# A change to a kernel

A Trainium2 kernel in raw Bass. Each change is traced through the code before it is run; then its result is given, and at the end why.

## The inputs

From the reference program:

~~~python
D_MODEL = 1024
BATCH = 1
SEQ = 512
DEPTH = 1
GRID_W = 64
CTX_LEN = 256
MIX_WIDTH = D_MODEL // 2
HEAD_DIM = 64
GQA_HEADS = MIX_WIDTH // HEAD_DIM
GQA_KV_HEADS = GQA_HEADS // 4
NA_HEADS = MIX_WIDTH // HEAD_DIM
NA_WIN_ROWS = 8
NA_WIN_COLS = 16
FOURIER_WIDTH = MIX_WIDTH
FOURIER_GROUPS = 4
FOURIER_GROUP_DIM = FOURIER_WIDTH // FOURIER_GROUPS
CONV_WIDTH = MIX_WIDTH
CONV_KERNEL = 31
N_BRANCHES = 4
N_EXPERTS = 16
N_EXPERT_GROUPS = 4
EXPERTS_PER_GROUP = N_EXPERTS // N_EXPERT_GROUPS
TOP_K = 2
EXPERT_FF = D_MODEL // 2
Q_BLOCK = 128
ROPE_THETA = 10000.0
EPS = 1e-6
ATTN_SCALE = HEAD_DIM ** -0.5
GQA_Q_WIDTH = GQA_HEADS * HEAD_DIM
GQA_KV_WIDTH = GQA_KV_HEADS * HEAD_DIM
NA_WIDTH = NA_HEADS * HEAD_DIM
PROJ_SIZES = (GQA_Q_WIDTH, GQA_KV_WIDTH, GQA_KV_WIDTH, NA_WIDTH, NA_WIDTH, NA_WIDTH,
              FOURIER_WIDTH, 2 * CONV_WIDTH, N_BRANCHES * D_MODEL)
PROJ_SPLITS = tuple(int(v) for v in np.cumsum(PROJ_SIZES)[:-1])
DEPTH_2 = 2
RET_HEADS = 4
def setup_inputs(seed=0):
    out = dict(first_inputs(seed))
    for name, value in second_inputs(seed + 1).items():
        if name != "x":
            out[name + "_2"] = value
    return out
def setup_inputs(seed=0):
    import zlib
    import numpy as np
    out = dict(_drawn_inputs(seed))
    spreads = {}
    factors = {'norm1_g': 3.274,
     'q_norm_g': 8.0,
     'k_norm_g': 8.0,
     'na_rpb': 8.0,
     'conv_b': 3.572,
     'conv_norm_g': 5.69,
     'attn_norm_w_2': 2.677,
     'ret_norm_w_2': 6.888,
     'dsa_kv_norm_w_2': 8.0,
     'final_norm_w_2': 2.669}
    for name, (base, spread) in spreads.items():
        noise = np.random.default_rng([zlib.crc32(name.encode()), seed]).standard_normal(out[name].shape)
        drawn = base * np.exp(spread * noise) if base else spread * noise
        out[name] = jnp.asarray(drawn.astype(out[name].dtype))
    for name, factor in factors.items():
        out[name] = (out[name] * factor).astype(out[name].dtype)
    return out
~~~

## The kernel

This version passes the check below. Parts that the changes do not touch are left out, as marked.

~~~python
from contextlib import ExitStack
import concourse.bass as bass
from concourse import mybir
import numpy as np
F32 = mybir.dt.float32
F32R = mybir.dt.float32r
I32 = mybir.dt.int32
ALU = mybir.AluOpType
ACT = mybir.ActivationFunctionType
AX = mybir.AxisListType
P = 128
D = 1024
S = 512
C = 256
HD = 64
NK = D // P
NT = S // P
# ... lines 18 to 20 left out
SCALE = HD ** -0.5
# ... lines 22 to 26 left out
NEXP = 16
# ... lines 28 to 33 left out
WIN = 127
# ... lines 35 to 42 left out
class Tally:
# ... lines 44 to 46 left out
    def at(self, name, k=1):
        v = self.n.get(name, 0) + k
        for i, adds in self.frames:
            if adds.get(name, 0):
                v = i * adds[name] + v
        return v
    def next(self, name, k=1):
        v = self.at(name, k)
        self.skip(name, k)
        return v
    def skip(self, name, k=1):
        self.n[name] = self.n.get(name, 0) + k
# ... lines 59 to 61 left out
        before = dict(self.n)
# ... lines 63 to 87 left out
def program(nc, t, out, turns, only_first=False):
    ctx = ExitStack()
    with ctx:
        def sb(name, shape, dt=F32):
            return ctx.enter_context(nc.sbuf_tensor(name, shape, dt))
        def flat(ap):
            return ap.rearrange("p a b -> p (a b)")
        sems = Sems(nc, ctx)
        X = sb("X", [P, NT, D])
        BIG = sb("BIG", [P, NT * D])
        hH, hL = sb("hH", [P, NK, S], F32R), sb("hL", [P, NK, S], F32R)
# ... lines 99 to 105 left out
        F = sb("F", [P, 2, 512])
# ... lines 107 to 111 left out
        VT = sb("VT", [P, V_ALL])
        MODP = sb("MODP", [P, 52, 2])
        MOD = MODP[:, 4:52, :]
        CF = sb("CF", [P, 2, NK, 2])
        CW = sb("CW", [P, 4, 32])
        AF = sb("AF", [P, 4, NK])
        IDN = sb("IDN", [P, P])
# ... lines 119 to 124 left out
        SM = sb("SM", [P, 4, 32])
# ... lines 126 to 131 left out
        BK = [BKP[:, i * 512:(i + 1) * 512] for i in range(4)]
        SC = ctx.enter_context(nc.psum_tensor("SCP", [P, 1024], F32))
        TP = ctx.enter_context(nc.psum_tensor("TPP", [P, 1024], F32))
        OB = [BK[0][:, 0:HD], BK[1][:, 0:HD]]
        OT = [BK[0][s * HD:(s + 1) * HD, :] for s in range(2)]
        SCS = [SC[:, :], BKP[:, 1024:2048]]
# ... lines 138 to 142 left out
        rpb_d = nc.dram_tensor("rpb_scratch", (8 * 15, 64, WIN), F32).ap()
        xg_d = nc.dram_tensor("xg_scratch", (NTILE * SLOTS, D), F32).ap()
        y_d = nc.dram_tensor("y_scratch", (NTILE * SLOTS, D), F32).ap()
        XN = BIG[:].rearrange("p (t d) -> p t d", t=NT)
        BV = BIG[:].rearrange("p (k s) -> p k s", k=NK)
# ... lines 148 to 154 left out
        SB = [AT[:, 2 * KEYS:3 * KEYS], flat(W[1][:, 2:4, :])[:, 0:KEYS]]
# ... lines 156 to 172 left out
        CVM, CVR, CVW = AT[:, 0:512], AT[:, 512:1024], AT[:, 1152:1664]
# ... lines 174 to 182 left out
        CU, CT = G[:, 0:4, :], G[:, 4:8, :]
# ... lines 184 to 191 left out
        IX = [SEL[:, tt, 0:(tt + 1) * P] for tt in range(NT)]
# ... lines 193 to 208 left out
        YT = [XN[:, 2 + b, :] for b in range(2)]
# ... lines 210 to 221 left out
        BANKS = [f"bank_free{j}" for j in range(4)]
        @block.sync
        def _(sp):
            T = Tally(sp, turns, "sp", {})
            slot = [0]
            def unit(src, n=UN):
# ... lines 228 to 230 left out
                sp.dma_start(W[s][:, :, 0:n], src.rearrange("(k p) n -> p k n", p=P)).then_inc(sems[f"w_landed{s}"], 16)
# ... lines 232 to 234 left out
            def load(dst, src, name):
                sp.dma_start(dst, src).then_inc(sems[name], 16)
# ... lines 237 to 280 left out
            sp.wait_ge(sems["norm_tr"], T.next("norm_tr", NK))
# ... lines 282 to 336 left out
            def retention_heads():
# ... lines 338 to 342 left out
                for s in range(2):
                    sp.wait_ge(sems[f"st_written{s}"], T.at(f"st_written{s}", stored(STORES_2, s, "sv" if s else "sqk")))
# ... lines 345 to 360 left out
            for s in range(2):
                sp.wait_ge(sems[f"st_written{s}"], T.at(f"st_written{s}", stored(STORES_1, s, "nv" if s else "kv")))
# ... lines 363 to 365 left out
            sp.wait_ge(sems["rpb_stored"], T.at("rpb_stored", 16 * 8))
            def na_bias(h, s):
                if isinstance(h, int) and h == 0:
                    sp.wait_ge(sems["xg_zeroed"], T.next("xg_zeroed", 16 * NTILE))
                for rr in range(2):
                    src = bass.AP(rpb_d.tensor, h * (15 * 64 * WIN) + ((1 - rr) * 64 * WIN + 63),
# ... lines 372 to 401 left out
            def experts_weights():
# ... lines 403 to 412 left out
                for m, (n, p) in enumerate(UNITS):
# ... lines 414 to 420 left out
                    if p < 4:
                        src = pick(t["w_expert_gu"][0], e)[p * 256:(p + 1) * 256, :]
                    else:
                        src = pick(t["w_expert_down"][0], e)[(p - 4) * 256:(p - 3) * 256, :]
# ... lines 425 to 470 left out
            for i in range(NT):
                sp.wait_ge(sems["out_ready"], T.next("out_ready"))
                sp.dma_start(out[0, i * P:(i + 1) * P, :], XN[:, i, :]).then_inc(sems["out_written"], 16)
            sp.wait_ge(sems["out_written"], T.next("out_written", 16 * NT))
        @block.gpsimd
        def _(pool):
# ... lines 477 to 483 left out
            def store(seq, name, dmas):
# ... lines 485 to 488 left out
                for dst, src in dmas:
                    pool.dma_start(dst, src).then_inc(sems[f"st_written{s}"], 16)
# ... lines 491 to 521 left out
            for i in range(NT):
                pool.wait_ge(sems["h2_ready"], i + 1)
                for k in range(2):
                    pool.indirect_dma_start(xg_d, bass.IndirectOffsetOnAxis(ap=SLOT[:, 2 * i + k:2 * i + k + 1], axis=0),
                                            XN[:, i, :], None).then_inc(sems["xg_written"], 16)
# ... lines 527 to 549 left out
        def _(pe):
            T = Tally(pe, turns, "pe", {"w_lo": 2})
            slot = [0]
            h, cx, aa = (hH[:], hL[:]), (cH, cL), (aH[:], aL[:])
            def unit(act, k0, form, n, start, stop, nj=4, ready=None):
# ... lines 555 to 559 left out
                for j in range(nj):
                    if start:
                        pe.wait_ge(sems[BANKS[j]], T.at(BANKS[j]))
# ... lines 563 to 575 left out
                if start:
                    for b in BANKS:
                        T.skip(b)
# ... lines 579 to 581 left out
            def turn(name, src, nt, nk):
                for k in range(nk):
                    if k >= 2:
                        pe.wait_ge(sems[name + "_free"], T.next(name + "_free"))
                    for i in range(nt):
                        c0 = (k % 2) * 512 + i * P
# ... lines 588 to 593 stand in the diff
            for j in range(4):
                mm = pe.transpose(TP[:, 128 + j * 32:128 + j * 32 + NTAP], CWR[:, j * P:(j + 1) * P],
                                  IDN[0:NTAP, 0:NTAP])
            mm.then_inc(sems["vec_tr"], 1)
            pe.wait_ge(sems["cs_val"], T.next("cs_val"))
            def mod_column(i):
                pe.wait_ge(sems["bank_free0"], T.next("bank_free0"))
                pe.wait_ge(sems["mod_out"], i)
                for j in range(4):
                    mm = pe.transpose(TP[:, j * 2:j * 2 + 2], F[0:2, 0, j * P:(j + 1) * P], IDN[0:2, 0:2])
                mm.then_inc(sems["mod_col"], 1)
            pe.wait_ge(sems["bank_free0"], T.next("bank_free0"))
            for m in range(2 * NMOD):
                pe.wait_ge(sems[f"w_landed{m % 4}"], T.next(f"w_landed{m % 4}", 16))
                if m % 2 == 0 and m > 0:
                    pe.wait_ge(sems["bank_free0"], T.at("bank_free0"))
# ... lines 610 to 616 left out
            T.skip("bank_free0", -1)
            pe.wait_ge(sems["mod_out"], NMOD)
            pe.wait_ge(sems["norm_xn"], T.next("norm_xn", NC))
            turn("norm", cols_of(CTN), NC, NK)
            pe.wait_ge(sems["norm_xn"], T.next("norm_xn", NT))
            turn("norm", cols_of(XN), NT, NK)
            blk(cx, "T", 256, 2, "norm_lo")
            blk(cx, "F")
            pe.wait_ge(sems["tm_ready"], T.next("tm_ready"))
            turn("sink", cols_of(TM), NC, 1)
            blk(cx, "T", UN, 2)
            blk(h, "T", ready="norm_lo")
# ... lines 629 to 668 left out
            def attend(count, loads, keys, PTB, read, beside=None):
                chunks = lambda n: range(0, keys(n % NT), 512)
                def scores(n):
# ... lines 672 to 675 left out
                    for c0 in range(0, nk, 512):
                        c1 = min(nk, c0 + 512)
                        dst = SCS[n % 2][:, c0:c1]
# ... lines 679 to 714 left out
                for b in BANKS:
                    pe.wait_ge(sems[b], T.at(b))
# ... lines 717 to 762 left out
            pe.wait_ge(sems["norm_xn"], T.next("norm_xn", NT))
            turn("norm", cols_of(XN), NT, NK)
            pe.wait_ge(sems["norm_lo"], T.next("norm_lo", NK))
# ... lines 766 to 781 left out
            def experts():
# ... lines 783 to 796 left out
                def unit_of(m, n, p):
# ... lines 798 to 803 left out
                    for kk in range(2):
                        for hf in range(2):
                            dst = BK[2 * (n % 2) + hf] if up else SC[:, hf * 512:(hf + 1) * 512]
                            c = slice(hf * 512, (hf + 1) * 512)
                            pe.matmul(dst, ah[:, k0 + kk, :], wh[:, kk, c], start=k0 + kk == 0, stop=False,
                                      skip_group_check=True)
                            pe.matmul(dst, ah[:, k0 + kk, :], wl[:, kk, c], start=False, stop=False, skip_group_check=True)
                            mm = pe.matmul(dst, al[:, k0 + kk, :], wh[:, kk, c], start=False, stop=k0 + kk == last,
                                           skip_group_check=True)
                    mm.then_inc(sems["gemm_done"], 4)
                for b in BANKS:
                    pe.wait_ge(sems[b], T.at(b))
# ... lines 816 to 831 left out
                    if p == 2 and n + 1 < NTILE:
                        if n > 0:
                            pe.wait_ge(sems["a_lo"], n)
                        x_turn(n + 1, 1)
                pe.wait_ge(sems["y_evac"], NTILE)
# ... lines 837 to 843 stand in the diff
                turn("sink", cols_of(TM), NT, 4)
                blk(h, "T", 384)
                blk(h, "F")
                pe.wait_ge(sems["tm_ready"], T.next("tm_ready"))
                turn("sink", cols_of(TM), NT, 3)
# ... lines 849 to 852 left out
                for i in range(NT):
                    mm = pe.matmul(TP[:, i * 256:(i + 1) * 256], CKT[:, i * P:(i + 1) * P], UVW,
# ... lines 855 to 858 left out
                turn("sink", cols_of(TM), NT, 1)
# ... lines 860 to 875 left out
                def ret(i):
                    for s in range(2):
                        pe.wait_ge(sems[f"head_landed{s}"], T.next(f"head_landed{s}", 64))
                        for kt in range(NT):
                            if kt >= 2:
                                pe.wait_ge(sems["ret_d"], T.next("ret_d"))
                            bank = SC if kt % 2 == 0 else TP
# ... lines 883 to 892 left out
                        pe.wait_ge(sems["ret_oe"], T.next("ret_oe"))
                for b in BANKS[:2]:
                    pe.wait_ge(sems[b], T.at(b))
                pe.sem_inc(sems["paused"], 1)
# ... lines 897 to 908 stand in the diff
                    unit(aa, 0, "T", UN, True, True)
                chunk(0, "norm_lo")
                pe.sem_inc(sems["paused"], 1)
                T.loop(FF // UN - 1, chunk)
# ... lines 913 to 915 left out
        def _(act):
# ... lines 917 to 919 left out
            def hi():
# ... lines 921 to 924 left out
                act.activation(WH[s][:], W[s][:], ACT.Copy).then_inc(sems["w_hi"], 1)
            def unit(evac=None, more=True):
                if more:
                    hi()
                T.skip("gemm_done:out", 4)
                if evac is not None:
                    T.skip("gemm_done:out", -4)
                    evac()
                    T.skip("gemm_done:out", 4)
            def blk(evac=None, more=True):
                unit()
                unit(evac, more)
                for b in BANKS:
                    T.skip(b)
            def out(j, nj=4):
                act.wait_ge(sems["gemm_done"], T.at("gemm_done:out", (j + 1) * (4 // nj)))
            def copies(dst, cols=UN, nj=4, ready=None):
                def go():
                    for j in range(nj):
                        out(j, nj)
                        act.activation(dst(j), BK[j][:, 0:cols], ACT.Copy).then_inc(sems[BANKS[j]], 1)
                    for j in range(nj, 4):
                        act.sem_inc(sems[BANKS[j]], 1)
                    if ready:
                        act.wait_ge(sems[BANKS[nj - 1]], T.at(BANKS[nj - 1]))
# ... lines 950 to 958 left out
            def sink(name, nk, dst, w=S):
                for k in range(nk):
                    act.wait_ge(sems[name + "_tr"], T.next(name + "_tr"))
                    act.activation(dst(k), TP[:, (k % 2) * 512:(k % 2) * 512 + w], ACT.Copy).then_inc(
                        sems[name + "_free"], 1)
                act.wait_ge(sems[name + "_free"], T.next(name + "_free", nk))
            def split(name, nk, dst, w=S):
# ... lines 966 to 971 stand in the diff
                        act.wait_ge(sems[ready], T.next(ready))
                    act.activation((CTN if nt == NC else XN)[:, i, :], src(i), ACT.Square, accum_out=SM[:, 0, i:i + 1]).then_inc(
                        sems[name + "_ss"], 1)
                    act.wait_ge(sems[name + "_ss"], T.next(name + "_ss"))
# ... lines 976 to 978 left out
            act.activation(WRH[:], WR, ACT.Copy).then_inc(sems["wr_hi"], 1)
            act.wait_ge(sems["x_landed"], T.next("x_landed", 16 * (NT + NC)))
            squares("norm", lambda i: CTX[i], NC)
            act.wait_ge(sems["norm_rd"], T.next("norm_rd"))
            squares("norm", lambda i: X[:, i, :], NT)
            act.wait_ge(sems["norm_rd"], T.next("norm_rd"))
            for i in range(NMOD):
                act.wait_ge(sems["mod_used"], 2 * i + 2)
                act.activation(F[0:2, 0, :], BK[0][0:2, :], ACT.Copy).then_inc(sems["bank_free0"], 1)
                T.skip("bank_free0")
            for b in range(4):
                T.skip(f"w_landed{b}", 8 * NMOD)
            hi()
            act.wait_ge(sems["mod_out"], NMOD)
            split("norm", NK, cH, C)
            split("norm", NK, hH[:])
# ... lines 995 to 998 left out
            def kv_sink(nt, ready):
                vt = flat(ST[0][:, 2:4, :]).rearrange("p (t c) -> p t c", t=8)
                sink("sink", 1, lambda k: ST[0][:, 0, 0:nt * P], nt * P)
                act.activation(vt[:, 0:nt, :], TM[:, 0:nt, P:256], ACT.Copy).then_inc(sems["act_self"], 1)
# ... lines 1003 to 1022 left out
            for g in range(4):
                act.wait_ge(sems["fo_a"], T.next("fo_a"))
                act.activation(flat(F[:]), SC[:], ACT.Copy).then_inc(sems["fo_cp"], 1)
                act.wait_ge(sems["fo_b"], T.next("fo_b"))
                act.activation(ST[0][:, g, :], TP[:, 0:512], ACT.Copy).then_inc(sems["fo_o"], 1)
# ... lines 1028 to 1035 left out
            def gate_hi(u, q):
# ... lines 1037 to 1039 left out
                act.activation(GWH[u][:, c], GWS[u][:, c], ACT.Copy).then_inc(sems["gt_hi"], 1)
# ... lines 1041 to 1049 left out
            def attend(count, keys, biased, PTB, beside=None, final=False):
                def rounded(s):
                    act.wait_ge(sems[f"qk_landed{s}"], T.next(f"qk_landed{s}", 64))
                    act.activation(QX[s], QS[s][:], ACT.Copy)
                    act.activation(KX[s][:, 0:keys(NT - 1)], KS[s][:, 0:keys(NT - 1)], ACT.Copy).then_inc(sems["head_hi"], 1)
                def exponential(n):
                    nk = keys(n % NT)
                    act.wait_ge(sems["head_nm"], T.next("head_nm"))
                    src = SB[n % 2] if biased else SCS[n % 2]
                    act.activation(PR[n % 2][:, 0:nk], src[:, 0:nk], ACT.Exp, bias=NM[:, n % 2:n % 2 + 1],
                                   scale=SCALE,
                                   accum_out=DEN[:, n % 2:n % 2 + 1]).then_inc(sems["head_exp"], 1)
                def body(last, first=False):
                    for n in range(2 * NT):
# ... lines 1064 to 1072 left out
                        for c, c0 in enumerate(range(0, keys(tt), 512)):
# ... lines 1074 to 1076 left out
                            act.activation(PTB[s][c][:, 0:(c1 - c0) // P, tt * P:(tt + 1) * P],
                                           TP[:, bank:bank + c1 - c0].rearrange("p (k q) -> p k q", q=P),
                                           ACT.Copy).then_inc(sems["head_ptc"], 1)
# ... lines 1080 to 1098 left out
            def y_hi(i):
# ... lines 1100 to 1104 left out
                act.activation(YH[i], YS[i], ACT.Copy).then_inc(sems["yb_hi"], 1)
# ... lines 1106 to 1120 left out
            def spread(name):
                act.wait_ge(sems[name + "_pe"], T.next(name + "_pe"))
                act.activation(GB, SC[:], ACT.Copy).then_inc(sems[name + "_gb"], 1)
            spread("g1")
            for k in range(NK):
                act.wait_ge(sems["m_go"], T.next("m_go")) if k == 0 else None
                act.activation(hH[:, k, :], BV[:, k, :], ACT.Copy).then_inc(sems["norm_hi"], 1)
            blk()
            act.wait_ge(sems["bc_pe"], T.next("bc_pe"))
            act.activation(A2B, SC[:], ACT.Copy).then_inc(sems["bc_gb"], 1)
            act.wait_ge(sems["bc_pe"], T.next("bc_pe"))
            act.activation(B2B, TP[:], ACT.Copy).then_inc(sems["bc_gb"], 1)
            blk()
            act.wait_ge(sems["bc_pe"], T.next("bc_pe"))
            act.activation(G2B, SC[:], ACT.Copy).then_inc(sems["bc_gb"], 1)
# ... lines 1136 to 1139 left out
            act.activation(LG, TP[0:NEXP, 0:S], ACT.Copy).then_inc(sems["rt_act"], 1)
            act.wait_ge(sems["rt_pe"], T.next("rt_pe"))
            act.activation(RT(0), TP[:, 512:576].rearrange("p (t e) -> p t e", t=NT), ACT.Sigmoid).then_inc(sems["rt_act"], 1)
            s0 = 1 - slot[0]
            def experts():
# ... lines 1145 to 1148 left out
                def hi_of(m):
                    at = [s0, 1 - s0, 2, 3][m % 4]
                    act.wait_ge(sems[f"w_landed{at}"], T.next(f"w_landed{at}", 16))
# ... lines 1152 to 1155 left out
                    act.activation(ring_h(m, s0), ring_w(m, s0), ACT.Copy).then_inc(sems["w_hi"], 1)
                def x_hi(n, half):
                    act.wait_ge(sems["x_tr"], 2 * n + half + 1)
                    act.activation(xtH[n % 2][:, half * 4:half * 4 + 4, :],
                                   TP[:, (1 - half) * 512:(2 - half) * 512].rearrange("p (k q) -> p k q", k=4),
                                   ACT.Copy).then_inc(sems["x_hi"], 1)
                def y_out(n):
# ... lines 1163 to 1165 left out
                    for hf in range(2):
                        ins = act.activation(YT[n % 2][:, hf * 512:(hf + 1) * 512], SC[:, hf * 512:(hf + 1) * 512], ACT.Copy)
                    ins.then_inc(sems["y_evac"], 1)
# ... lines 1169 to 1171 left out
                for n, p in STEPS:
# ... lines 1173 to 1177 left out
                    if p == 1 and n > 0:
                        act.wait_ge(sems["a_tr"], n)
                        act.activation(atH, TP[:, 0:512].rearrange("p (k q) -> p k q", k=UK), ACT.Copy).then_inc(sems["a_hi"], 1)
# ... lines 1181 to 1187 left out
            slot[0] = s0
            squares("norm", lambda i: X[:, i, :], NT, "x3")
            act.wait_ge(sems["norm_rd"], T.next("norm_rd"))
            def layer(l):
# ... lines 1192 to 1198 stand in the diff
                    for j in range(4):
                        out(j)
                        act.activation(ST[1][:, j, 0:256], BK[j][:, 0:256], ACT.Copy)
                        act.activation(SG[:, j, :], BK[j][:, 256:512], ACT.Sigmoid).then_inc(sems["sg_sig"], 1)
# ... lines 1203 to 1212 left out
                def index_kw():
                    for j in range(4):
                        out(j)
                        act.activation(TM[:, j, 0:64], BK[j][:, 0:64], ACT.Copy)
                        act.activation(TM[:, j, 64:128], BK[j][:, 0:64], ACT.Copy)
                        act.activation(WIX[:, j, :], BK[j][:, 64:72], ACT.Copy,
                                       scale=8 ** -0.5 * 64 ** -0.5).then_inc(sems[BANKS[j]], 1)
                    act.wait_ge(sems[BANKS[3]], T.at(BANKS[3]))
# ... lines 1221 to 1224 left out
                act.activation(ST[0][:, 2:4, :], SC[:].rearrange("p (k s) -> p k s", k=2), ACT.Copy)
                act.activation(ST[1][:, :, 0:256], TP[:].rearrange("p (t c) -> p t c", t=NT), ACT.Copy).then_inc(
# ... lines 1227 to 1245 left out
                blk(copies(lambda j: ST[1][:, j, :], UN, 4, "st_filled1"))
                begin2("dv")
                blk(copies(lambda j: ST[0][:, j, :], UN, 4, "st_filled0"), False)
                act.wait_ge(sems["sel_done"], T.next("sel_done"))
# ... lines 1250 to 1261 stand in the diff
                            if j < 4:
                                out(j)
                                act.activation(G[:, j, :], BK[j], ACT.Relu).then_inc(sems["e_sig"], 1)
                            if j:
                                act.wait_ge(sems[BANKS[j - 1]], T.at(BANKS[j - 1]))
                                act.activation(aH[:, j - 1, :], F[:, (j - 1) % 2, :], ACT.Copy).then_inc(sems["hid_hi"], 1)
# ... lines 1268 to 1279 left out
            if not only_first:
                for s in range(2):
                    act.wait_ge(sems[f"st_written{s}"], T.next(f"st_written{s}", held[s]))
                    T.skip(f"st_written{s}", -16 * [k for n, b, k in STORES_2 if b == s][-1])
                    held[s] = 16 * [k for n, b, k in STORES_2 if b == s][-1]
                T.loop(2, layer)
                squares("norm", lambda i: X[:, i, :], NT, "x4")
        @block.vector
        def _(v):
# ... lines 1289 to 1293 left out
            def link(ins):
                ins.then_inc(sems[link_sem], 1)
                v.wait_ge(sems[link_sem], T.next(link_sem))
            def lo():
# ... lines 1298 to 1300 left out
                v.tensor_tensor(WL[s][:], W[s][:], WH[s][:].bitcast(F32), ALU.subtract).then_inc(sems["w_lo"], 1)
# ... lines 1302 to 1312 left out
            def skip_banks():
                for b in BANKS:
                    T.skip(b)
            def out(j):
                v.wait_ge(sems["gemm_done"], T.at("gemm_done:out", j + 1))
# ... lines 1318 to 1328 left out
            def normed(name, src, dst, nt):
                stats(src, name, nt, D)
                for i in range(nt):
                    v.tensor_scalar(dst[:, i, :], src(i), SM[:, 2, i:i + 1], None, ALU.mult).then_inc(sems[name + "_xn"], 1)
                v.wait_ge(sems[name + "_xn"], T.next(name + "_xn", nt))
            def split(name, nk, H, L, scale, bias=None, w=S):
                def rest(k):
                    v.wait_ge(sems[name + "_hi"], T.next(name + "_hi"))
                    v.tensor_tensor(L[:, k, :], F[:, k % 2, 0:w], H[:, k, :].bitcast(F32), ALU.subtract).then_inc(
                        sems[name + "_lo"], 1)
                for k in range(nk):
                    v.wait_ge(sems[name + "_tr"], T.next(name + "_tr"))
                    if k >= 2:
                        v.wait_ge(sems[name + "_lo"], T.next(name + "_lo"))
                    src = TP[:, (k % 2) * 512:(k % 2) * 512 + w]
                    if scale is None:
                        ins = v.tensor_copy(F[:, k % 2, 0:w], src)
                    elif bias is None:
                        ins = v.tensor_scalar(F[:, k % 2, 0:w], src, scale(k), None, ALU.mult)
                    else:
                        ins = v.tensor_scalar(F[:, k % 2, 0:w], src, scale(k), bias(k), ALU.mult, ALU.add)
                    ins.then_inc(sems[name + "_free"], 1)
                    if k:
# ... lines 1352 to 1357 stand in the diff
                ss = lambda r: SM[:, r, 0:n].rearrange("p (t h) -> p t h", t=nt)
                link(v.tensor_tensor(sq, x4, x4, ALU.mult))
                link(v.tensor_reduce(ss(0), sq, AX.X, ALU.add))
                link(v.tensor_scalar(SM[:, 1, 0:n], SM[:, 0, 0:n], 1.0 / hd, EPS, ALU.mult, ALU.add))
                rsqrt(SM[:, 2, 0:n], SM[:, 1, 0:n], SM[:, 3, 0:n])
# ... lines 1363 to 1378 left out
            v.tensor_copy(VT[:], TP[:, 0:V_ALL])
            v.tensor_copy(CW[:, :, 0:NTAP], TP[:, 128:256].rearrange("p (j k) -> p j k", j=4)[:, :, 0:NTAP])
            for m in range(2):
                ins = v.tensor_copy(CF[:, 1, :, m], TP[:, V_C + 8 * m:V_C + 8 * m + 8])
            link(ins)
# ... lines 1384 to 1388 left out
            v.tensor_tensor(WRL[:], WR, WRH[:].bitcast(F32), ALU.subtract).then_inc(sems["wr_lo"], 1)
            normed("norm", lambda i: CTX[i], CTN, NC)
            normed("norm", lambda i: X[:, i, :], XN, NT)
            T.skip("bank_free0", NMOD)
            for i in range(NMOD):
                v.wait_ge(sems["mod_col"], T.next("mod_col"))
                v.tensor_copy(MOD[:, i * 4:i * 4 + 4, :].rearrange("p a b -> p (a b)"), TP[:, 0:8]).then_inc(sems["mod_out"], 1)
# ... lines 1396 to 1398 left out
            for r, c0, m, g in ((0, 8, 0, V_N1), (1, 8, 1, V_N1), (2, 32, 0, V_N2)):
                ins = v.scalar_tensor_tensor(AF[:, r, :], MOD[:, c0:c0 + 8, m], 1.0, VT[:, g:g + 8], ALU.add, ALU.mult)
# ... lines 1401 to 1425 left out
            def conv_in():
# ... lines 1427 to 1429 left out
                v.wait_ge(sems[BANKS[3]], T.at(BANKS[3]))
            v.wait_ge(sems["rpb_stored"], T.at("rpb_stored", 16 * 8))
            link(v.memset(Z[:], 0.0))
            blk(conv_in, False)
            def attend(count, keys, bias, put_out, load_incs, other=None, beside=None):
                def remainders(s):
# ... lines 1436 to 1438 left out
                    v.tensor_tensor(KL[s][:, 0:nk], KS[s][:, 0:nk], KX[s][:, 0:nk].bitcast(F32),
                                    ALU.subtract).then_inc(sems["head_lo"], 1)
# ... lines 1441 to 1477 left out
                v.wait_ge(sems["w_lo"], T.at("w_lo", 0))
# ... lines 1479 to 1495 left out
                v.wait_ge(sems["head_oe"], T.at("head_oe", 0))
# ... lines 1497 to 1502 left out
            v.wait_ge(sems["st_written1"], T.at("st_written1", stored(STORES_1, 1, "nv")))
            def gate_lo(u, q):
                c = slice(q * 512, (q + 1) * 512)
                v.wait_ge(sems["gt_hi"], T.next("gt_hi"))
                v.tensor_tensor(GWL[u][:, c], GWS[u][:, c], GWH[u][:, c].bitcast(F32), ALU.subtract).then_inc(sems["gt_lo"], 1)
            def conv_taps(j0):
                def go(i, n):
# ... lines 1510 to 1513 left out
                    at = n if isinstance(i, int) and i == 0 else i * (2 * NT) + n
                    for j in (j0, j0 + 1):
                        x, w = Z[:, j, bass.ds(at, S)], CW[:, j, bass.ds(at, 1)]
                        if isinstance(i, int) and i == 0 and n == 0:
                            ins = v.tensor_scalar(CU[:, j, :], x, w, None, ALU.mult)
                        else:
                            ins = v.scalar_tensor_tensor(CU[:, j, :], x, w, CU[:, j, :], ALU.mult, ALU.add)
# ... lines 1521 to 1537 left out
            v.wait_ge(sems["st_written0"], T.at("st_written0", stored(STORES_1, 0, "fourier")))
# ... lines 1539 to 1542 left out
            def y_lo(i):
                v.wait_ge(sems["yb_hi"], T.next("yb_hi"))
                v.tensor_tensor(YL[i], YS[i], YH[i].bitcast(F32), ALU.subtract).then_inc(sems["yb_used"], 1)
            def conv_square():
                for j in range(4):
                    ins = v.tensor_scalar(CU[:, j, :], CU[:, j, :], VT[:, V_CB + j:V_CB + j + 1], None, ALU.add)
# ... lines 1549 to 1555 left out
            def conv_scale():
                for j in range(4):
                    ins = v.scalar_tensor_tensor(CU[:, j, :], CU[:, j, :], VT[:, V_CG + j:V_CG + j + 1], CVR,
# ... lines 1559 to 1565 left out
            def gated(i, hb):
                def go():
                    v.wait_ge(sems[f"gt_back{hb}"], 16 * (i + 1))
                    for j in range(4):
                        dst = BV[:, hb * 4 + j, :] if i == 0 else F[:, j % 2, :]
                        out(j)
                        v.tensor_tensor(dst, BK[j], GTS[hb][:, j, :], ALU.mult).then_inc(sems[BANKS[j]], 1)
                        if i:
                            v.wait_ge(sems[BANKS[j]], T.at(BANKS[j]))
                            link(v.tensor_tensor(BV[:, hb * 4 + j, :], BV[:, hb * 4 + j, :], F[:, j % 2, :], ALU.add))
                    v.wait_ge(sems[BANKS[3]], T.at(BANKS[3]))
# ... lines 1577 to 1601 left out
            for k in range(NK):
                v.wait_ge(sems["norm_hi"], T.next("norm_hi"))
                v.tensor_tensor(hL[:, k, :], BV[:, k, :], hH[:, k, :].bitcast(F32), ALU.subtract).then_inc(sems["norm_lo"], 1)
            for dst, src in ((flat(ST[0][:])[:, D:2 * D], AF[:, 2, :]), (flat(ST[1][:])[:, 0:D], MOD[:, 24:24 + NK, 0]),
                             (flat(ST[1][:])[:, D:2 * D], MOD[:, 40:40 + NK, 0])):
                ins = v.tensor_copy(dst.rearrange("p (k c) -> p k c", k=NK), src.unsqueeze(2).to_broadcast([P, NK, P]))
# ... lines 1608 to 1611 left out
            def add_x(hb, gain, ready=None):
                def go():
                    for j in range(4):
# ... lines 1615 to 1618 left out
                        if gain:
                            v.tensor_tensor(F[:, j % 2, :], BK[j], GB[:, hb * UN:(hb + 1) * UN], ALU.mult).then_inc(
                                sems[BANKS[j]], 1)
                            v.wait_ge(sems[BANKS[j]], T.at(BANKS[j]))
                            link(v.tensor_tensor(xs, xs, F[:, j % 2, :], ALU.add))
                        else:
                            v.tensor_tensor(xs, xs, BK[j], ALU.add).then_inc(sems[BANKS[j]], 1)
                            if ready:
                                v.wait_ge(sems[BANKS[j]], T.at(BANKS[j]))
# ... lines 1628 to 1632 left out
            v.wait_ge(sems["norm_lo"], T.next("norm_lo", NK))
# ... lines 1634 to 1636 left out
            for i in range(NT):
                link(v.tensor_tensor(XN[:, i, :], XN[:, i, :], A2B, ALU.mult))
                v.tensor_tensor(XN[:, i, :], XN[:, i, :], B2B, ALU.add).then_inc(sems["h2_ready"], 1)
# ... lines 1640 to 1660 left out
            for e in range(NEXP):
                ins = v.memset(SM[:, 3, e:e + 1], float(NEXP - e))
# ... lines 1663 to 1719 left out
            def hidden(make):
                def rest(j):
                    v.wait_ge(sems["hid_hi"], T.next("hid_hi"))
                    v.tensor_tensor(aL[:, j, :], F[:, j % 2, :], aH[:, j, :].bitcast(F32), ALU.subtract).then_inc(
# ... lines 1724 to 1736 left out
            def experts():
                def lo_of(m):
                    v.wait_ge(sems["w_hi"], T.next("w_hi"))
                    v.tensor_tensor(ring_l(m, s0), ring_w(m, s0), ring_h(m, s0).bitcast(F32), ALU.subtract).then_inc(
                        sems["w_lo"], 1)
                    T.skip("w_lo")
                def x_lo(n, half):
                    v.wait_ge(sems["x_hi"], 2 * n + half + 1)
                    k4 = slice(half * 4, half * 4 + 4)
                    v.tensor_tensor(xtL[n % 2][:, k4, :],
                                    TP[:, (1 - half) * 512:(2 - half) * 512].rearrange("p (k q) -> p k q", k=4),
                                    xtH[n % 2][:, k4, :].bitcast(F32), ALU.subtract).then_inc(sems["x_lo"], 1)
# ... lines 1749 to 1751 left out
                for n, p in STEPS:
# ... lines 1753 to 1755 left out
                    if p == 1 and n > 0:
                        v.wait_ge(sems["a_hi"], n)
                        v.tensor_tensor(atL, TP[:, 0:512].rearrange("p (k q) -> p k q", k=UK), atH.bitcast(F32),
                                        ALU.subtract).then_inc(sems["a_lo"], 1)
# ... lines 1760 to 1765 left out
                T.skip("gemm_done:out", 4 * NUNIT)
            experts()
            slot[0] = s0
            for i in range(NT):
                v.wait_ge(sems[f"yc_landed{i}"], 32)
                link(v.tensor_scalar(XN[:, i, :], XN[:, i, :], GW[:, i, 0:1], None, ALU.mult))
                link(v.scalar_tensor_tensor(XN[:, i, :], Y2[:, i, :], GW[:, i, 1:2], XN[:, i, :], ALU.mult, ALU.add))
                link(v.tensor_tensor(XN[:, i, :], XN[:, i, :], G2B, ALU.mult))
                link(v.tensor_tensor(X[:, i, :], X[:, i, :], XN[:, i, :], ALU.add))
                v.sem_inc(sems["x3"], 1)
            def final(name, dst, ready, gain):
                stats(None, name, NT, D)
                v.wait_ge(sems["gf_landed"], T.next("gf_landed", 16))
                for i in range(NT):
                    ins = v.scalar_tensor_tensor(dst(i), X[:, i, :], SM[:, 2, i:i + 1], gain, ALU.mult, ALU.mult)
                    link(ins)
                    v.sem_inc(sems[ready], 1)
            if only_first:
                final("norm", lambda i: XN[:, i, :], "out_ready", GF1)
                return
            final("norm", lambda i: X[:, i, :], "x4", GF1)
            v.sem_inc(sems["es_free"], 1)
            def layer(l):
# ... lines 1789 to 1795 stand in the diff
                x16 = TM.rearrange("p t (h d) -> p t h d", d=32)
                a16 = T1.rearrange("p t (h d) -> p t h d", d=32)
                x4, a4, b4 = (q.rearrange("p t (h x d) -> p t h x d", x=2, d=32) for q in (TM, T1, T2))
                shp = [P, NT, 8, 32]
                ts = TS.unsqueeze(2).to_broadcast(shp)
# ... lines 1801 to 1803 left out
                v.tensor_tensor(x4[:, :, :, 0, :], a4[:, :, :, 0, :], b4[:, :, :, 0, :], ALU.subtract)
# ... lines 1805 to 1819 left out
                for tt in range(1, NT):
                    nk = (tt + 1) * P
                    for ih in range(8):
                        v.wait_ge(sems["ix_act"], T.next("ix_act"))
                        w = WIX[:, tt, ih:ih + 1]
                        if ih == 0:
                            ins = v.tensor_scalar(IX[tt], F[:, n % 2, 0:nk], w, None, ALU.mult)
                        else:
                            ins = v.scalar_tensor_tensor(IX[tt], F[:, n % 2, 0:nk], w, IX[tt], ALU.mult, ALU.add)
                        ins.then_inc(sems["ix_dve"], 1)
# ... lines 1830 to 1849 left out
                def ret(i):
                    for s in range(2):
# ... lines 1852 to 1858 left out
                        for tt in range(NT):
                            v.wait_ge(sems["ret_o"], T.next("ret_o"))
                            v.tensor_copy(XN[:, tt, bass.ds(i * (2 * HD) + s * HD, HD)], OB[tt % 2]).then_inc(
# ... lines 1862 to 1864 left out
                T.skip("ret_oe", 4 * NT)
                selected(NT - 1)
                v.wait_ge(sems["ret_oe"], T.at("ret_oe", 0))
                o4 = XN[:, :, 0:256].rearrange("p t (h d) -> p t h d", h=4)
# ... lines 1869 to 1873 left out
                link(v.tensor_tensor(o4, o4, bc(1), ALU.subtract))
# ... lines 1875 to 1879 left out
                link(v.tensor_tensor(XN[:, :, 0:256], XN[:, :, 0:256], RNW[:].unsqueeze(1).to_broadcast([P, NT, 256]), ALU.mult))
                link(v.tensor_tensor(XN[:, :, 0:256], XN[:, :, 0:256], SG, ALU.mult))
                def biased(src):
                    def go(s, tt, sc, sb, most):
                        nk = (tt + 1) * P
                        link(add_max(sb[:, 0:nk], sc[:, 0:nk], src(tt, nk), most))
                    return go
                def to_split(k0):
                    def go(i, s):
                        part = lambda ap: ap[s * HD:(s + 1) * HD, bass.ds(i + k0, 1), :].rearrange("p a q -> p (a q)")
                        link(v.tensor_copy(part(hH), OT[s]))
                        v.tensor_tensor(part(hL), OT[s], part(hH).bitcast(F32), ALU.subtract).then_inc(sems["head_oe"], 1)
                    return go
                v.wait_ge(sems["xb_landed"], T.next("xb_landed", 16))
                attend(12, lambda tt: (tt + 1) * P, biased(lambda tt, nk: SEL[:, tt, 0:nk]), to_split(2), 0,
                       biased(lambda tt, nk: XB[:, S - nk:S]))
# ... lines 1896 to 1907 stand in the diff
                        return v.tensor_tensor(dst, BK[j], G[:, j, :], ALU.mult)
                    blk(hidden(relu_squared))
                    for hf in range(2):
                        unit(add_x(hf, False, None if more or hf == 0 else "x4"), more or hf == 0)
# ... lines 1912 to 1916 left out
            final("norm", lambda i: XN[:, i, :], "out_ready", GF)
# ... lines 1918 to 1978 left out
~~~

## The check

Each version is built for the chip and then run in the instruction-level simulator with its race detector on. The run must end, and the outputs must be finite and agree with the reference within bounds. A version can fail by a data race, a semaphore race, a deadlock, NaN or inf, wrong values, a read of memory that it has not written, or a refusal by the build. The simulator fills memory that was never written with NaN and refuses most reads of bytes that still belong to an earlier tile.

## Change 1, to the kernel above

~~~diff
--- before.py
+++ after.py
@@ -588,6 +588,14 @@
                         mm = pe.transpose(TP[:, c0:c0 + P], src(i, k), IDN[:])
                     mm.then_inc(sems[name + "_tr"], 1)
                 pe.wait_ge(sems[name + "_free"], T.next(name + "_free", min(2, nk)))
+            def turn_direct(src, nk):
+                for k in range(nk):
+                    if k >= 2:
+                        pe.wait_ge(sems["norm_lo"], T.at("norm_lo", k - 1))
+                    for i in range(NT):
+                        c0 = (k % 2) * 512 + i * P
+                        mm = pe.transpose(TP[:, c0:c0 + P], src(i, k), IDN[:])
+                    mm.then_inc(sems["norm_tr"], 1)
             cols_of = lambda v: (lambda i, k: v[:, i, k * P:(k + 1) * P])
             pe.wait_ge(sems["vec_landed"], T.next("vec_landed", 16 * 11))
             pe.transpose(TP[:, 0:V_ALL], VR, IDN[0:V_ALL, 0:V_ALL])
@@ -837,7 +845,7 @@
             experts()
             def layer(l):
                 pe.wait_ge(sems["norm_xn"], T.next("norm_xn", NT))
-                turn("norm", cols_of(XN), NT, NK)
+                turn_direct(cols_of(XN), NK)
                 blk(h, "T", ready="norm_lo")
                 blk(h, "T")
                 pe.wait_ge(sems["tm_ready"], T.next("tm_ready"))
@@ -897,12 +905,12 @@
                 T.loop(2, ret)
                 attend(12, 1, lambda tt: (tt + 1) * P, PTB_2, "head_nm")
                 pe.wait_ge(sems["mix_ready"], T.next("mix_ready"))
-                turn("norm", cols_of(XN), NT, 2)
+                turn_direct(cols_of(XN), 2)
                 pe.wait_ge(sems["norm_lo"], T.next("norm_lo", 2))
                 blk(h, "T")
                 blk(h, "T")
                 pe.wait_ge(sems["norm_xn"], T.next("norm_xn", NT))
-                turn("norm", cols_of(XN), NT, NK)
+                turn_direct(cols_of(XN), NK)
                 def chunk(c, ready=None):
                     blk(h, "F", ready=ready)
                     unit(aa, 0, "T", UN, True, True, ready="hid_lo")
@@ -966,6 +974,15 @@
                 for k in range(nk):
                     act.wait_ge(sems[name + "_free"], T.next(name + "_free"))
                     act.activation(dst[:, k, :], F[:, k % 2, 0:w], ACT.Copy).then_inc(sems[name + "_hi"], 1)
+            def split_direct(nk, dst, scale=None):
+                for k in range(nk):
+                    act.wait_ge(sems["norm_tr"], T.next("norm_tr"))
+                    src = TP[:, (k % 2) * 512:(k % 2) * 512 + S]
+                    if scale is None:
+                        ins = act.activation(dst[:, k, :], src, ACT.Copy)
+                    else:
+                        ins = act.activation(dst[:, k, :], src, ACT.Copy, scale=scale(k))
+                    ins.then_inc(sems["norm_hi"], 1)
             def squares(name, src, nt, ready=None):
                 for i in range(nt):
                     if ready:
@@ -1192,7 +1209,7 @@
                 hi()
                 squares("norm", lambda i: X[:, i, :], NT, "x4")
                 act.wait_ge(sems["norm_rd"], T.next("norm_rd"))
-                split("norm", NK, hH[:])
+                split_direct(NK, hH[:], lambda k: AF[:, 3, k:k + 1])
                 blk(copies(lambda j: TM[:, j, :], UN, 4, "tm_in"))
                 begin2("rv")
                 def ret_vg():
@@ -1250,12 +1267,12 @@
                 attend(12, lambda tt: (tt + 1) * P, True, PTB_2)
                 act.wait_ge(sems["mix_ready"], T.next("mix_ready"))
                 hi()
-                split("norm", 2, hH[:])
+                split_direct(2, hH[:])
                 blk()
                 blk()
                 squares("norm", lambda i: X[:, i, :], NT, "x5")
                 act.wait_ge(sems["norm_rd"], T.next("norm_rd"))
-                split("norm", NK, hH[:])
+                split_direct(NK, hH[:], lambda k: AF[:, 3, k:k + 1])
                 def chunk(c, more=True):
                     def relu():
                         for j in range(5):
@@ -1352,6 +1369,18 @@
                         rest(k - 1)
                 rest(nk - 1)
                 v.wait_ge(sems[name + "_lo"], T.next(name + "_lo", 2))
+            def split_direct(nk, H, L, scale=None):
+                for k in range(nk):
+                    v.wait_ge(sems["norm_hi"], T.next("norm_hi"))
+                    src = TP[:, (k % 2) * 512:(k % 2) * 512 + S]
+                    if scale is None:
+                        ins = v.tensor_tensor(L[:, k, :], src, H[:, k, :].bitcast(F32), ALU.subtract)
+                    else:
+                        ins = v.scalar_tensor_tensor(L[:, k, :], src, scale(k), H[:, k, :].bitcast(F32), ALU.mult,
+                                                     ALU.subtract)
+                    ins.then_inc(sems["norm_lo"], 1)
+                T.skip("norm_tr", nk)
+                v.wait_ge(sems["norm_lo"], T.next("norm_lo", nk))
             def rms(x4, nt, nh, gain, hd=HD):
                 n = nt * nh
                 sq = flat(T1)[:, 0:n * hd].rearrange("p (t h d) -> p t h d", t=nt, h=nh)
@@ -1789,7 +1818,7 @@
                 lo()
                 link(v.tensor_copy(AF[:, 3, :], VT[:, bass.ds(l * 8 + V_ATT, 8)]))
                 normed("norm", lambda i: X[:, i, :], XN, NT)
-                split("norm", NK, hH[:], hL[:], lambda k: AF[:, 3, k:k + 1])
+                split_direct(NK, hH[:], hL[:], lambda k: AF[:, 3, k:k + 1])
                 v.wait_ge(sems["lay_landed"], T.next("lay_landed", 16 * 6))
                 blk()
                 v.wait_ge(sems["tm_in"], T.next("tm_in"))
@@ -1896,12 +1925,12 @@
                 v.sem_inc(sems["mix_ready"], 1)
                 lo()
                 v.sem_inc(sems["es_free"], 1)
-                split("norm", 2, hH[:], hL[:], None)
+                split_direct(2, hH[:], hL[:])
                 blk(add_x(0, False))
                 blk(add_x(1, False, "x5"))
                 link(v.tensor_copy(AF[:, 3, :], VT[:, bass.ds(l * 8 + V_MLP, 8)]))
                 normed("norm", lambda i: X[:, i, :], XN, NT)
-                split("norm", NK, hH[:], hL[:], lambda k: AF[:, 3, k:k + 1])
+                split_direct(NK, hH[:], hL[:], lambda k: AF[:, 3, k:k + 1])
                 def chunk(c, more=True):
                     def relu_squared(dst, j):
                         v.wait_ge(sems["e_sig"], T.next("e_sig"))
~~~

### Trace

1. Hunks in order.
   - PE gains `turn_direct(src, nk)`: writes TP halves `(k % 2) * 512`, waits `T.at("norm_lo", k - 1)`, increments `norm_tr`, never touches `norm_free`.
   - PE `layer`: three `turn("norm", ...)` calls (nk 8, 2, 8) become `turn_direct`.
   - ACT gains `split_direct`: waits `T.next("norm_tr")`, reads TP, writes hH, increments `norm_hi`.
   - ACT `layer`: three `split` calls become `split_direct`, two with `scale=AF[:, 3, k:k + 1]`.
   - DVE gains `split_direct`: waits `norm_hi`, reads TP and H, writes L, increments `norm_lo`, then `T.skip("norm_tr", nk)`.
   - DVE `layer`: three `split` calls become `split_direct`. F drops out of this path.

2. PE slot reuse. With `norm_lo` at base B, k=0 and k=1 do not wait. For k=2, `T.at("norm_lo", 1)` is B+1, so DVE has finished column 0, the last user of half 0. For k=5 the value is B+4, so columns 0 to 3 are done and half 1 (column 3) is free. For k=7 it is B+6, so column 5 is done. `at` does not advance the tally, so the base stays B for the consumer that follows. The order PE write, ACT read, DVE read, PE write is closed by `norm_lo`, given that DVE waited for ACT's `norm_hi`.

3. Does the lost tail wait on `norm_free` leave TP unguarded? After the first call comes `blk(h, "T", ready="norm_lo")`. After the second comes `pe.wait_ge(sems["norm_lo"], T.next("norm_lo", 2))`. After the third comes `chunk(0, "norm_lo")`. The interior of `unit` with `ready` is left out, but the first and third already used that argument to consume the column counts. Since each `norm_lo` follows both TP reads of its column, the tail is covered by the same waits that guard hL.

4. `norm_free` accounting. The old call cost PE (nk-2)+2 = nk, ACT nk, and DVE incremented nk. All three go together at the three sites, and earlier calls keep theirs balanced. No printed waiter is starved.

5. DVE counts. `norm_hi`: one wait per column, as the old `rest(k)` did. `norm_lo`: old split took nk-2 in the loop plus 2 at the end, and new takes nk at the end. Equal. `T.skip("norm_tr", nk)` keeps the DVE's own tally moving now that it no longer waits there. These tallies are per engine: each block builds its own `T = Tally(...)`.

6. Operands. `scalar_tensor_tensor` takes one PSUM tensor (TP), one SBUF tensor (hH) and an SBUF pointer scalar. The Trainium skill's PSUM page allows at most one PSUM tensor input and does not count pointer scalars. ACT reads PSUM and writes SBUF with a per-partition scale, which the ScalarE page allows. Each TP half is 512 fp32 = 2 KiB, one bank. ACT on column k+1 and DVE on column k sit in different banks when the handshake holds.

7. Is ACT's new wait on `norm_tr` at the right number? The rule in the printed code is `next`: `v = self.at(name, k); self.skip(name, k)`, with `at` starting from `self.n.get(name, 0)`. A name that ACT has never counted starts at 0. The printed ACT splits used before the layers are `split("norm", NK, cH, C)` and `split("norm", NK, hH[:])`. The retained body is `act.wait_ge(sems[name + "_free"], T.next(name + "_free"))`, then the activation with `norm_hi`. It neither waits on nor skips `norm_tr`. Before this change only DVE (`split`) and one SP wait printed consume that name.

8. What does the semaphore hold when the first layer begins? PE ran `turn("norm", cols_of(CTN), NC, NK)`, adding 8; `turn("norm", cols_of(XN), NT, NK)`, adding 8; and after the mixing part a third `turn("norm", cols_of(XN), NT, NK)`, adding 8. Each column does `mm.then_inc(sems[name + "_tr"], 1)`. So it is 24 at least, while the printed ACT lines leave ACT's tally at 0. Some ACT lines are left out, including the constructor; none printed counts `norm_tr`, and the diff adds no such count to ACT, whereas it does add one to DVE.

9. Running ACT in layer 0: column 0 waits for `norm_tr >= 1`, column 7 for 8. All eight hold already, with the value at 24. The second call waits 9 and 10, the third 11 to 18. Eighteen per trip: in layer 1, `i * adds[name]` gives 19 to 36, while layer 0's own transposes have brought the semaphore to 24+18 = 42. Every ACT wait in both layers is met by old increments.

10. Does another wait hold ACT back? Before the split it does `squares("norm", ..., "x4")` and waits `norm_rd`. DVE in `normed` next makes the XN rows and increments `norm_xn` four times; only then does PE pass `T.next("norm_xn", NT)` and start writing TP. So after `norm_rd` ACT is free to issue `act.activation(dst[:, 0, :], TP[:, 0:512], ...)` before, or during, PE's transposes of column 0. Nothing orders that read against the PE write. The old path had `norm_free`, which DVE raised only after its own correct `norm_tr` wait. That was ACT's only link to PE here, and it is gone.

11. Consequences. ACT reads TP bank 0 while PE writes it, in unordered fashion; the Trainium skill's PSUM page names two engines on one bank and quadrant at once as a collision. ACT can also raise all eight `norm_hi` early, so DVE's wait, satisfied by ACT alone, lets DVE read TP before PE writes, and `norm_lo` rises so PE's slot waits pass too. hH and hL then hold old TP contents: wrong values as well, but on the way the access pair is unordered. No cycle appears, since every wait is met early rather than late.

12. Weighing: slot reuse, tail, DVE tally and operands all close. ACT's `norm_tr` count is behind by at least 24 on the printed lines, and the missing order is present on every schedule. Stale values follow the race. The forecast is a data race on TP between ACT's activation and PE's transpose in the first layer. The remaining doubt is a left-out ACT line that already counts `norm_tr`.

Verdict before the run: it fails with a data race (chance of passing: 9 in 100).

### Result

The version failed with a data race.

~~~text
PsumBankConflict: PSUM bank conflict (core 0): PE WRITE(TPP) and the earlier Activation READ(TPP) both use PSUM bank 6, partitions 0-31, and nothing orders them: the earlier instruction is Activation instruction #765 and engine PE is only synchronized with Activation instructions through #758.
Prior Instruction I-11874 : ACT Activation wait:S[norm_tr]>=R[Activation_tmp_11871] out=[dt.float32r@hH_set+3072:[[4096, 128], [1, 512]]] in=[dt.float32@TPP_set:[[1024, 128], [1, 512]], 0, dt.float32@AF_set+30:[[32, 128], [1, 1]], 0] func=ActivationFunctionType.Copy  update:S[norm_hi]++1
Current Instruction I-7678 :  PE Matmult wait:S[norm_xn]>=R[PE_tmp_7675] out=[dt.float32@TPP_set:[[1024, 128], [1, 128]]] in=[dt.float32@IDN_set:[[128, 128], [1, 128]], dt.float32@BIG_set:[[4096, 128], [1, 128]]] start_tensor_calc=True stop_tensor_calc=True is_transpose=True tile_size=(128, 128) tile_position=(0, 0) 
~~~

## Trying a fix

Steps 7 to 10 found it: ACT #765 reads TPP for column 6 (hH offset 3072, AF offset 30), while PE's column 0 transpose is ordered only after #758. ACT's retained `split` must count its `norm_tr` columns, which also follows any left-out norm split.

~~~diff
--- before.py
+++ after.py
@@ -975,4 +975,6 @@
                     act.wait_ge(sems[name + "_free"], T.next(name + "_free"))
                     act.activation(dst[:, k, :], F[:, k % 2, 0:w], ACT.Copy).then_inc(sems[name + "_hi"], 1)
+                if name == "norm":
+                    T.skip("norm_tr", nk)
             def split_direct(nk, dst, scale=None):
                 for k in range(nk):
~~~

With two printed splits and a likely third before the router, ACT enters layer 0 at 24, so its waits become 25 to 42, then 43 to 60. Each read then follows its own transposes, and `norm_lo` closes slot reuse. The remaining risks are that a left-out `turn` has no matching ACT split, or that a hidden line already skips `norm_tr`. The printed handshakes otherwise balance, so passing is likely. Chance of passing: 88 in 100.

The patched version passed the check.

The pass confirms that ACT's tally was the fault, and the patch cures it: each new ACT wait now asks for its own column. It adds no wait and gives up no part of the change. That a third `split` stands in left-out lines stayed a guess, which the run supports without showing the line. The patched version was not run on a chip.

## Why change 1 failed

The rule is in `at` and `next`: a wait's target counts only what that engine's own tally has counted, whatever the semaphore already holds. Before the change ACT was held by `norm_free`, which DVE raised only after its own correctly counted `norm_tr` wait. A chip would be harmed too: ACT can read old contents of TP, and the Trainium skill's PSUM page says that engines overlapping on one bank and quadrant raise `PSUM_COLLISION`.

The trace in hindsight. The forecast was right. Steps 7 to 10 decided it, and their recount holds: 8 + 8 + 8 = 24 before the layers, 8 + 2 + 8 = 18 a trip, and second-trip waits of 19 to 36 against 42. Step 2 went too far: its stated condition, that DVE waited for ACT's `norm_hi`, holds, and `norm_lo` does order each slot's reads before its next write, but nothing puts ACT's read after PE's write of the same column, as step 10 shows. Step 6 closed only on the condition that the handshake holds, which fails for the same reason. Steps 3, 7 and 8 rested partly on left-out lines. The message and the pass of the patched version settle the doubt named in step 12: no left-out ACT line made up the count. That the pair belongs to the first layer call stays likely, not proved.

To carry over. When a change makes an engine wait on a semaphore it did not consume before, and targets come from a per-engine tally, compare that engine's tally with the semaphore's value at its first new wait: earlier increments that the engine never counted can make the wait pass too early.
